# A change to a kernel

A Trainium2 kernel in Tile. Each change is traced through the code before it is run; then its result is given, and at the end why.

## The inputs

From the reference program:

~~~python
D_MODEL = 1024
BATCH = 1
SEQ = 1024
DEPTH = 1
GRID_W = 64
CTX_LEN = 256
D_MIX = D_MODEL
CONV_W = 4
CHUNK = 64
EPS = 1e-6
DA = D_MIX // 4
NH_A = 4
DH_A = DA // NH_A
DB = D_MIX // 2
HEAD_B = 64
NH_B = DB // HEAD_B
NG_B = 2
HPG_B = NH_B // NG_B
D_STATE = 64
DC = D_MIX - DA - DB
NB_C = 4
BW_C = DC // NB_C
RG_C = 8.0
D_FF = 4 * D_MODEL
SPLITS = (DA, DA, DA, DA, 2 * NH_A, 2 * NH_A, DB, DB, NG_B * D_STATE, NG_B * D_STATE, 2 * NH_B, DC, DC)
P_IN = sum(SPLITS)
kernel_name = "hybrid_mlstm_ssd_rglru_prefix_dit_block"
_first_inputs = setup_inputs
_narrow_inputs = setup_inputs
~~~

The reference program's inputs, by name, type and shape:

~~~text
x: float32 [1, 1024, 1024]
c: float32 [1, 1024]
ctx: float32 [1, 256, 1024]
c_ctx: float32 [1024]
w_ada: float32 [1, 1024, 6144]
b_ada: float32 [1, 6144]
g_mix: float32 [1, 1024]
w_in: float32 [1, 1024, 2848]
conv_a_w: float32 [1, 4, 512]
conv_a_b: float32 [1, 512]
b_ig: float32 [1, 2, 4]
b_fg: float32 [1, 2, 4]
g_head_a: float32 [1, 4, 64]
conv_b_w: float32 [1, 4, 768]
conv_b_b: float32 [1, 768]
dt_bias: float32 [1, 2, 8]
a_log: float32 [1, 2, 8]
d_skip: float32 [1, 8]
g_norm_b: float32 [1, 512]
conv_c_w: float32 [1, 4, 256]
conv_c_b: float32 [1, 256]
w_rg: float32 [1, 2, 2, 4, 64, 64]
b_rg: float32 [1, 2, 2, 256]
lam: float32 [1, 2, 256]
w_out: float32 [1, 1024, 1024]
g_mlp: float32 [1, 1024]
w_mlp1: float32 [1, 1024, 4096]
b_mlp1: float32 [1, 4096]
w_mlp2: float32 [1, 4096, 1024]
b_mlp2: float32 [1, 1024]
g_final: float32 [1024]
~~~

## The kernel

This version passes the check below. Parts that the changes do not touch are left out, as marked.

~~~python
from contextlib import ExitStack, contextmanager
import concourse.bass as bass
import concourse.tile as tile
from concourse import mybir
from concourse.masks import make_identity
F32 = mybir.dt.float32
F32R = mybir.dt.float32r
AF = mybir.ActivationFunctionType
ALU = mybir.AluOpType
AX = mybir.AxisListType
PSUM = bass.MemoryType.PSUM
DRAM = bass.MemoryType.DRAM
P = 128
D = 1024
KT = 8
NL = 1024
# ... lines 17 to 25 left out
PLAN = {'grp': 4.72, 'mb': (0.0, 3.08), 'ms': (39.34, 8.5), 'mo': 181.77, 'sb': (125.0, 1.31), 'ss': (148.5, 14.0), 'x0': 38.04, 'x1': 60.46, 'x2': 100.69, 'x3': 94.27, 'cT': 90.23, 'bT': 101.49, 'z0': 132.58, 'z1': 142.48, 'z2': 206.37, 'z3': 168.95, 'gr0': 192.38, 'gr1': 203.69, 'o0': 250.26, 'o1': 260.87}
def tok(c):
    return c * P if c < 8 else CO + (c - 8) * P
def body(nc, tc, a, out):
    V, S, G, T, SY = nc.vector, nc.scalar, nc.gpsimd, nc.tensor, nc.sync
    est = ExitStack()
    def pool(name, bufs=1, side=None, space=None):
        kw = {}
        if side is not None:
            kw["side"] = side
        if space is not None:
# ... lines 37 to 39 left out
    def mm(o, l, r, start=True, stop=True):
        return T.matmul(o, l, r, start=start, stop=stop)
    RS = [None] * 3
    def rstd(w, ss, n, scale):
        v, r, t = w[:, n:2 * n], w[:, 2 * n:3 * n], w[:, 3 * n:4 * n]
        V.tensor_scalar(out=v, in0=ss, scalar1=scale, scalar2=EPS, op0=ALU.mult, op1=ALU.add)
        if n <= 4:
            RS[0] = G.tensor_tensor(out=r, in0=v, in1=MHALF.broadcast_to([P, n]), op=ALU.pow)
            return r
        S.activation(out=t, in_=v, func=AF.Sqrt)
        V.reciprocal(out=r, in_=t)
        V.tensor_tensor(out=t, in0=r, in1=r, op=ALU.mult)
        V.tensor_tensor(out=t, in0=t, in1=v, op=ALU.mult)
        V.tensor_scalar(out=t, in0=t, scalar1=-0.5, scalar2=1.5, op0=ALU.mult, op1=ALU.add)
        V.tensor_tensor(out=r, in0=r, in1=t, op=ALU.mult)
# ... lines 55 to 85 left out
    V.tensor_copy(out=identR, in_=ident)
    ones = cst.tile([P, P], F32, name="ones")
    G.memset(ones, 1.0)
    V1 = cst.tile([P, 103], F32, name="V1")
    MHALF = V1[:, 102:103]
    G.memset(MHALF, -0.5)
    V2 = cst.tile([P, 72], F32, name="V2")
    SCL = cst.tile([P, KT, 32], F32, name="SCL")
    G.memset(SCL, 0.0)
# ... lines 95 to 115 left out
    with ExitStack() as st:
# ... lines 117 to 122 left out
        def rows(dst, r0, ap1d, n):
            SY.dma_start(out=dst[r0:r0 + n, :], in_=ap1d.rearrange("(r q) -> r q", q=P))
# ... lines 125 to 147 left out
        G.memset(GB, 0.0)
# ... lines 149 to 154 left out
        def vecs2_use():
# ... lines 156 to 159 left out
            mm(pv[:, 0:24], ones[0:1, :], ROW[0:1, :])
# ... lines 161 to 181 left out
        def modulate(gi, k, src):
# ... lines 183 to 191 left out
            (G if k % 2 else V).tensor_tensor(out=l, in0=xm, in1=h.bitcast(F32), op=ALU.subtract)
# ... lines 193 to 199 left out
        def ada_half(hf):
# ... lines 201 to 216 left out
            V.scalar_tensor_tensor(out=MODC[:, 1, c0:c0 + 4], in0=MODC[:, 1, c0:c0 + 4], scalar=1.0, in1=V1[:, c0:c0 + 4].unsqueeze(2).broadcast_to([P, 4, 2]),
# ... lines 218 to 244 left out
    class Ring:
        def __init__(self, po, n, cols, name, dt=F32):
            self.t = [po.tile([P, cols], dt, name=f"{name}{i}") for i in range(n)]
            self.i = 0
        def get(self, shape):
            t = self.t[self.i % len(self.t)]
            self.i += 1
            n = 1
            for s_ in shape[1:]:
                n *= s_
            v = t[0:shape[0], 0:n]
            if len(shape) == 3:
                v = v.rearrange("p (a b) -> p a b", a=shape[1])
            elif len(shape) == 4:
                v = v.rearrange("p (a b c) -> p a b c", a=shape[1], b=shape[2])
            return v
    mix = ExitStack()
    kq = mix.enter_context(pool("kq"))
    qT = [kq.tile([P, NL], F32, name=f"qT{j}") for j in range(2)]
    KV = kq.tile([P, 4, 1286], F32, name="KV")
    kT = [KV[:, j, :] for j in range(2)]
    vT = [KV[:, 2 + j, :] for j in range(2)]
    SAt = [kq.tile([P, 1040], F32, name=f"SA{j}") for j in range(2)]
    pmx = ExitStack()
    psm = pmx.enter_context(pool("psm", space=PSUM))
    pT = Ring(psm, 2, 512, "pst")
    pA, pB, pL = (Ring(psm, 1, 512, n_) for n_ in ("psa", "psb", "psl"))
    pAB = (pA, pB)
# ... lines 273 to 279 left out
    def wsplit(name, loads, n, split):
        hs, ls = [], []
        for h in range(2):
# ... lines 283 to 287 left out
            if split:
                G.memset(wh[:, :, 0:64].bitcast(F32), 0.0)
                G.memset(wl[:, :, 0:64].bitcast(F32), 0.0)
# ... lines 291 to 296 left out
            for ph, pl, pr in parts:
                S.activation(out=ph, in_=pr, func=AF.Copy)
                (V if split or name[0:2] == "xr" else G).tensor_tensor(out=pl, in0=pr, in1=ph.bitcast(F32), op=ALU.subtract)
# ... lines 300 to 302 left out
    def proj(name, col, segs, evac, gates=False):
# ... lines 304 to 314 left out
        for grp in ([(0,), (1, 2)] if len(segs) == 3 else [(0,), (1,)]):
# ... lines 316 to 325 left out
            with pri:
                for k in range(KT):
                    h, l = hs[k // 4][:, k % 4, 0:m], ls[k // 4][:, k % 4, 0:m]
                    for seg in grp:
                        mm(ps[seg], h, rhs_x(seg, 0, k), start=(k == 0), stop=False)
                        mm(ps[seg], h, rhs_x(seg, 1, k), start=False, stop=False)
                    for seg in grp:
                        mm(ps[seg], l, rhs_x(seg, 0, k), start=False, stop=(k == KT - 1))
# ... lines 334 to 337 left out
    def pads(xp):
        G.memset(xp[:, 0:2], 0.0)
        G.memset(xp[:, 1026:1028], 0.0)
        G.memset(xp[:, 1284:1286], 0.0)
# ... lines 342 to 353 left out
    def conv_feature(name, col, segs, cw, cb, xp, dest, act=False, twice=False):
        full = len(segs) == 3
        pads(xp)
        if act and full:
            G.memset(dest[:, 1024:1026], 0.0)
# ... lines 359 to 373 left out
    V.tensor_reduce(out=IB[0:64], in_=ident[0:64, 0:64].rearrange("p (a h) -> p h a", h=8), axis=AX.X, op=ALU.add)
    IRB = gp.tile([P, 4], F32, name="IRB")
    IRA = gp.tile([P, 4], F32, name="IRA")
    UP = slice(64, 128)
    V.tensor_reduce(out=IB[UP], in_=ident[UP, 64:128].rearrange("p (a h) -> p h a", h=8), axis=AX.X, op=ALU.add)
    V.tensor_reduce(out=IRB[UP], in_=ident[UP, 64:128].rearrange("p (a e) -> p e a", e=4), axis=AX.X, op=ALU.add)
    V.tensor_reduce(out=IRA[UP], in_=IB[UP].rearrange("p (j b) -> p j b", b=2), axis=AX.X, op=ALU.add)
    SEL = gp.tile([P, 8], F32, name="SEL")
    V.tensor_reduce(out=SEL[0:64, 0:2], in_=ident[0:64, 0:64].rearrange("p (a s r) -> p s a r", s=2, r=16), axis=AX.XY, op=ALU.add)
    V.tensor_reduce(out=SEL[UP, 2:4], in_=IB[UP].rearrange("p (g e) -> p g e", e=4), axis=AX.X, op=ALU.add)
    V.tensor_reduce(out=SEL[UP, 4:6], in_=IB[UP].rearrange("p (j b) -> p b j", b=2), axis=AX.X, op=ALU.add)
    SB_ = gp.tile([P, 2, 2, 64], F32R, name="SELB")
    SA_ = gp.tile([P, 2, 2, 64], F32R, name="SELA")
    G.memset(SA_.bitcast(F32), 0.0)
    G.memset(SB_.bitcast(F32), 0.0)
    for d in range(2):
        r = slice(64 + 32 * d, 96 + 32 * d)
        V.tensor_copy(out=SB_[r, d], in_=SEL[r, 2:4].unsqueeze(2).broadcast_to([32, 2, 64]))
        V.tensor_scalar(out=SA_[r, d], in0=SEL[r, 4:6].unsqueeze(2).broadcast_to([32, 2, 64]), scalar1=0.03125, scalar2=None, op0=ALU.mult)
    DSK = gp.tile([P, 4], F32, name="DSK")
    for q in range(2):
        V.tensor_copy(out=DSK[64 * q:64 * q + 64], in_=ROWB[64 * q:64 * q + 64, 0:8].rearrange("p (j q) -> p q j", q=2)[:, q])
    MK = [gp.tile([P, P], F32R, name=f"MK{d}") for d in range(2)]
    wA = gp.tile([P, 2, 10, 4], F32, name="wA")
    enA = gp.tile([P, 2, 10, 4], F32, name="enA")
    decA = gp.tile([P, 2, 10, 2], F32, name="decA")
# ... lines 400 to 403 left out
    for t in (TA, TB_):
        G.memset(t.bitcast(F32), 0.0)
# ... lines 406 to 410 left out
    def gate_math(GR, tri, g1, g2, g3, g4, LR, MR):
        tt = V.tensor_tensor
        TF, TB = tri[:, 0:128], tri[:, 128:256]
        G.affine_select(out=TF, in_=ones, pattern=[[1, P]], base=0, channel_multiplier=-1, compare_op=ALU.is_ge, fill=0.0)
        G.affine_select(out=TB, in_=ones, pattern=[[-1, P]], base=0, channel_multiplier=1, compare_op=ALU.is_ge, fill=0.0)
# ... lines 416 to 433 left out
        V.tensor_copy(out=GT[:, :, 0:48], in_=pg[:, 0:480].rearrange("p (c j) -> p c j", j=48))
# ... lines 435 to 437 left out
        U = sub(g2, 240, cdj, c=10, d=2)
# ... lines 439 to 447 left out
        V.tensor_copy(out=X, in_=GX[:, :, :, 4:16])
        V.tensor_scalar(out=X[:, :, :, 0:4], in0=X[:, :, :, 0:4], scalar1=-1.0, scalar2=None, op0=ALU.mult)
        S.activation(out=U, in_=X, func=AF.Abs)
        S.activation(out=Ea, in_=U, func=AF.Exp, scale=-1.0)
        V.tensor_scalar(out=U, in0=Ea, scalar1=1.0, scalar2=None, op0=ALU.add)
        S.activation(out=SP, in_=U, func=AF.Ln)
        V.tensor_scalar(out=Dd, in0=U, scalar1=-1.0, scalar2=None, op0=ALU.add)
        tt(out=Dd, in0=Ea, in1=Dd, op=ALU.subtract)
        V.reciprocal(out=U, in_=U)
        tt(out=Dd, in0=Dd, in1=U, op=ALU.mult)
        tt(out=SP, in0=SP, in1=Dd, op=ALU.add)
        flat = "p c d j -> p (c d j)"
        V.scalar_tensor_tensor(out=SP.rearrange(flat), in0=X.rearrange(flat), scalar=0.0, in1=SP.rearrange(flat), op0=ALU.max, op1=ALU.add)
        S.activation(out=nA, in_=ROWB[:, 8:24], func=AF.Exp)
        V.tensor_scalar(out=nA, in0=nA, scalar1=-1.0, scalar2=None, op0=ALU.mult)
        V.tensor_scalar(out=LD[:, :, :, 0:4], in0=SP[:, :, :, 0:4], scalar1=-1.0, scalar2=None, op0=ALU.mult)
        tt(out=LD[:, :, :, 4:12], in0=SP[:, :, :, 4:12], in1=nA.rearrange("p (d h) -> p d h", d=2).unsqueeze(1).broadcast_to([P, 10, 2, 8]), op=ALU.mult)
        V.tensor_copy(out=dtB.rearrange("p d c h -> p c d h"), in_=SP[:, :, :, 4:12])
        for dst, tms in ((BC, (TF, TB)), (BCc, TC), (SF, TS)):
            pc = pB.get([P, 512])
            for d, tm in enumerate(tms):
                mm(pc[:, d * 120:(d + 1) * 120], tm, LD[:, :, d, :])
            V.tensor_copy(out=dst.rearrange("p d c j -> p (d c j)"), in_=pc[:, 0:240])
        LT = tri[:, 768:1128].rearrange("p (c j) -> p c j", j=36)
        G.memset(LT, 0.0)
        for d in range(2):
            V.tensor_copy(out=LT[:, :, 32 * d:32 * d + 4], in_=LD[:, :, d, 0:4])
        for q in range(3):
            n = 4 if q < 2 else 2
            pl = pT.get([P, 512])
# ... lines 478 to 480 left out
        G.memset(MR[0:36, 0:1280], 0.0)
# ... lines 482 to 499 left out
        for d, r in ((0, 127), (1, 0)):
            sel = ident[:, r:r + 1].broadcast_to([P, P])
            mm(pe[:, d * 120:(d + 1) * 120], sel, BC[:, d])
            mm(pe[:, 240 + d * 40:280 + d * 40], sel, M[:, d])
        V.tensor_copy(out=BE.rearrange("p d c j -> p (d c j)"), in_=pe[:, 0:240])
        V.tensor_copy(out=ME.rearrange("p d c j -> p (d c j)"), in_=pe[:, 240:320])
        G.memset(MP, 0.0)
        V.tensor_copy(out=MP[:, 0, 9], in_=ME[:, 0, 8])
        V.tensor_copy(out=MP[:, 0, 0], in_=ME[:, 0, 9])
        V.tensor_copy(out=MP[:, 0, 1:8], in_=ME[:, 0, 0:7])
        V.tensor_copy(out=MP[:, 1, 0:9], in_=ME[:, 1, 1:10])
# ... lines 511 to 513 left out
        def split8(dst, base, w, src):
            dv = dst.rearrange("p c (d j) -> p d c j", d=2)
# ... lines 516 to 525 left out
        S.activation(out=L1, in_=L1, func=AF.Exp)
# ... lines 527 to 529 left out
        S.activation(out=wA, in_=L2, func=AF.Exp)
        tt(out=MP, in0=MP, in1=ME, op=ALU.subtract)
        tt(out=MP, in0=MP, in1=BE[:, :, :, 0:4], op=ALU.add)
        S.activation(out=MP, in_=MP, func=AF.Exp)
        MPj = MP.rearrange("p d c (j q) -> p d c j q", q=2)
        for q in range(2):
            V.tensor_copy(out=decA[64 * q:64 * q + 64], in_=MPj[64 * q:64 * q + 64, :, :, :, q])
        S.activation(out=enA, in_=M, func=AF.Exp, scale=-1.0)
        split8(TXB, 0, 8, cc[:, :, 0:8])
        V.tensor_scalar(out=tb, in0=cc, scalar1=-1.0, scalar2=None, op0=ALU.mult)
        V.tensor_scalar(out=wB, in0=dtB, scalar1=TINY, scalar2=None, op0=ALU.max)
        S.activation(out=wB, in_=wB, func=AF.Ln)
        tt(out=tb, in0=tb, in1=wB, op=ALU.add)
        split8(TXB, 16, 8, tb[:, :, 0:8])
        S.activation(out=tb, in_=cs, func=AF.Exp)
        split8(TRB, 0, 8, tb[:, :, 0:8])
        S.activation(out=wB, in_=SF[:, :, :, 4:12], func=AF.Exp)
# ... lines 547 to 549 left out
    def lam_prep():
# ... lines 551 to 553 left out
        S.activation(out=u, in_=lam, func=AF.Abs)
        S.activation(out=e, in_=u, func=AF.Exp, scale=-1.0)
        V.tensor_scalar(out=u, in0=e, scalar1=1.0, scalar2=None, op0=ALU.add)
        S.activation(out=l, in_=u, func=AF.Ln)
        V.tensor_scalar(out=w, in0=u, scalar1=-1.0, scalar2=None, op0=ALU.add)
        V.tensor_tensor(out=w, in0=e, in1=w, op=ALU.subtract)
        V.reciprocal(out=u, in_=u)
        V.tensor_tensor(out=w, in0=w, in1=u, op=ALU.mult)
        V.tensor_tensor(out=l, in0=l, in1=w, op=ALU.add)
        V.tensor_scalar(out=w, in0=lam, scalar1=-1.0, scalar2=0.0, op0=ALU.mult, op1=ALU.max)
        V.tensor_tensor(out=l, in0=l, in1=w, op=ALU.add)
        V.tensor_scalar(out=CP[:, 12:16], in0=l, scalar1=-8.0, scalar2=None, op0=ALU.mult)
        V.tensor_scalar(out=CP[:, 20:24], in0=l, scalar1=8.0, scalar2=None, op0=ALU.mult)
    WRG = SAt[0][:, 0:1024].rearrange("p (m q) -> p m q", q=P)
# ... lines 568 to 576 left out
    def rglru(ft, xc, sets, t):
        n = FEW
        for g in range(2):
            for d in range(2):
                bcol = V1[:, 34 + (d * 2 + g) * 2 + ft:35 + (d * 2 + g) * 2 + ft]
                for c0, w in ((0, 512), (512, 512), (1024, 258)):
                    ps = pT.get([P, w])
                    mm(ps, WRG[:, (d * 2 + g) * 2 + ft, :], xc[:, c0:c0 + w])
# ... lines 585 to 604 left out
        V.tensor_tensor(out=hc.rearrange("p (r c) -> p c r", c=64), in0=sets[0][0][:, 0:NL].rearrange("p (c r) -> p c r", r=16),
                        in1=sets[1][0][:, 0:NL].rearrange("p (c r) -> p c r", r=16), op=ALU.add)
        SY.dma_start(out=HCD[ft], in_=hc)
    def kqv(xps):
        for j in range(2):
            conv_feature(f"q{j}", C_Q + j * P, SEG_L, [46 + 4 * t + j for t in range(4)], 62 + j, xps[j], qT[j], twice=True)
        for j in range(2):
            conv_feature(f"k{j}", C_K + j * P, SEG_A, [46 + 4 * t + 2 + j for t in range(4)], 64 + j, xps[j], kT[j], twice=True)
        for j in range(2):
            plain_feature(f"v{j}", C_V + j * P, SEG_A, vT[j])
    class Sub(Ring):
        def __init__(self, tiles):
            self.t = tiles
            self.i = 0
    ada_pos = [0]
    GD = drp.tile([32, P], F32, name="GD")
    def ada_flush(r):
        pm = psx[:, 0:4]
        for i in range(4):
            mm(pm[:, i:i + 1], ACCA[:, i * P:(i + 1) * P], ones[:, 0:1])
        V.tensor_tensor(out=MODL[:, 4 * r:4 * r + 4], in0=pm, in1=V2[:, 4 * r:4 * r + 4], op=ALU.add)
    def ada_late(n):
        for _ in range(n):
            i = ada_pos[0]
            ada_pos[0] += 1
            r, k = i // KT, i % KT
            if k == 0 and 0 < r <= 8:
                ada_flush(r - 1)
                if r == 8:
                    V.scalar_tensor_tensor(out=MODL[:, 16:24], in0=MODL[:, 16:24], scalar=1.0, in1=V2[:, 32:40], op0=ALU.add, op1=ALU.mult)
                    T.transpose(psx[0:32, 0:P], MODL, ident)
                    S.activation(out=WX[0][0:32, 0:P], in_=psx[0:32, 0:P], func=AF.Copy)
                    SY.dma_start(out=GD, in_=WX[0][0:32, 0:P])
            if r >= 8:
                return
            t = radt.get([P, 512])
            SY.dma_start(out=t, in_=w_ada[k * P:(k + 1) * P, 2048 + 512 * r:2560 + 512 * r])
            if k == 0:
                V.tensor_scalar(out=ACCA, in0=t, scalar1=SCL[:, k, 0:1], scalar2=None, op0=ALU.mult)
            else:
                V.scalar_tensor_tensor(out=ACCA, in0=t, scalar=SCL[:, k, 0:1], in1=ACCA, op0=ALU.mult, op1=ALU.add)
    with ExitStack() as st:
        cp = st.enter_context(pool("cp"))
        radt = Ring(cp, 6, 512, "radt")
        t_ = [GR if i == 1 else cp.tile([P, 1284 if i % 8 else 1286], F32, name=f"cp{i}") for i in range(10)]
        pads(t_[0])
        def ev_gates(seg, ps):
            c0, c1 = (seg * 512, seg * 512 + 512) if seg < 2 else (1024, 1280)
            S.activation(out=GR[0:48, c0:c1], in_=ps, func=AF.Identity, bias=GB[0:48, 0:1])
        proj("gate", None, SEG_A, ev_gates, gates=True)
        G.memset(WRG, 0.0)
        for hb in range(2):
            SY.dma_start(out=WRG[64 * hb:64 * hb + 64, :, 64 * hb:64 * hb + 64],
                         in_=a["w_rg"][0].rearrange("d g (t hb) c e -> hb c (d g t) e", hb=2)[hb])
        lam_prep()
        rglru_feature(0, t_[0], t_[8])
        gate_math(GR, t_[2], t_[3], t_[4], t_[5], t_[6], t_[7], t_[9])
        sets = ((t_[1], t_[2], t_[3]), (t_[4], t_[5], t_[6]))
        rglru(0, t_[8], sets, t_[7])
        rglru_feature(1, t_[0], t_[9])
        rglru(1, t_[9], sets, t_[7])
        PD[0] = PD[0] + [pA.t[0], pB.t[0], pL.t[0]]
        kqv((t_[0], t_[8]))
        PD[0] = PD[0][0:2]
    grx.close()
    radt = Sub([WX[0]])
    abx = ExitStack()
    a2 = mix.enter_context(pool("a2"))
    ab = abx.enter_context(pool("ab", side="right"))
    bT = ab.tile([P, 1286], F32, name="bT")
    cT = ab.tile([P, NL], F32, name="cT")
    xp2 = ab.tile([P, 1286], F32, name="xp2")
    xq = ab.tile([P, 1286], F32, name="xq")
    r2 = Ring(a2, 4, 512, "r2")
    rsp = Sub([WX[0]])
    rzk = Sub([WX[1]])
    r4 = Ring(ab, 2, 1024, "r4")
    r1 = Ring(ab, 6, 260, "r1")
    r4b = Sub(r4.t + [xp2[:, 0:1024], xq[:, 0:1024]])
    rbd = Ring(a2, 2, 1024, "rbd", F32R)
    rbr = Ring(a2, 2, 512, "rbr", F32R)
    rcol = Ring(a2, 4, P, "rcol", F32R)
    rrow = Ring(ab, 1, P, "rrow")
    rst = Ring(ab, 2, 260, "rst")
    rden = Ring(ab, 2, 8, "rden")
    XB = yx.tile([P, 4096], F32, tag="yx", bufs=5, name="XB")
    SBt = XB[:, 0:2048].rearrange("p (c f) -> p c f", f=256)
    rxk = Sub([XB[:, 2048 + 512 * i:2560 + 512 * i] for i in range(2)])
    rxd = Sub([XB[:, 3072 + 512 * i:3584 + 512 * i] for i in range(2)])
    ORD = ([8, 9, 0, 1, 2, 3, 4, 5, 6, 7], [9, 8, 7, 6, 5, 4, 3, 2, 1, 0])
    KTD = drp.tile([10, P, 256], F32, name="KTD")
    VTD = drp.tile([10, P, 260], F32, name="VTD")
    XTD = drp.tile([10, P, 512], F32, name="XTD")
    BTD = drp.tile([10, P, P], F32, name="BTD")
    def kv_load(c):
        kt, vx = r1.get([P, 256]), r1.get([P, 260])
        SY.dma_start(out=kt, in_=KTD[c])
        SY.dma_start(out=vx, in_=VTD[c])
        return kt, vx.rearrange("p (h e) -> p h e", e=65)
    def kv_tok(c):
        pt = pT.get([P, 4, P])
        for j in range(2):
            T.transpose(pt[:, j, :], kT[j][:, tok(c):tok(c) + P], ident)
            T.transpose(pt[:, 2 + j, :], vT[j][:, tok(c):tok(c) + P], ident)
        kt = r1.get([P, 256])
        S.activation(out=kt, in_=pt[:, 0:2, :].rearrange("p j t -> p (j t)"), func=AF.Copy)
        vx = r1.get([P, 4, 65])
# ... lines 712 to 740 stand in the diff
                kt, vx = kv_tok(c)
# ... lines 742 to 748 stand in the diff
            G.memset(t.bitcast(F32), 0.0)
    def rows_cols(TXR, c, nh, IR, nr):
        px = pT.get([P, P])
        T.transpose(px, TXR[:, c, :].bitcast(F32), ident)
        col = [rcol.get([P, P]) for d in range(2)]
        row = rrow.get([P, P])
        for d in range(2):
            r = slice(32 * d, 32 * d + 32)
            S.activation(out=col[d][r], in_=px[r], func=AF.Identity, scale=SEL[r, 1:2], bias=SEL[r, 0:1])
        V.tensor_scalar(out=row[0:64], in0=px[0:64], scalar1=SEL[0:64, 0:1], scalar2=SEL[0:64, 1:2], op0=ALU.mult, op1=ALU.add)
        bd = rbd.get([P, nh, P])
        V.tensor_tensor(out=bd[0:64], in0=row[0:64].unsqueeze(1).broadcast_to([64, nh, P]), in1=IB[0:64, 0:nh].unsqueeze(2).broadcast_to([64, nh, P]), op=ALU.mult)
        br = rbr.get([P, nr, P])
        V.tensor_tensor(out=br[UP], in0=px[UP].unsqueeze(1).broadcast_to([64, nr, P]), in1=IR[UP, 0:nr].unsqueeze(2).broadcast_to([64, nr, P]), op=ALU.mult)
        return col, bd, br
    def expL(d, col, bd, h0, out, ring=pL):
        ps = ring.get([P, 4, P])
        mm(ps, col[d], bd[:, h0:h0 + 4, :], start=True, stop=False)
        mm(ps, identR, MK[d].unsqueeze(1).broadcast_to([P, 4, P]), start=False, stop=True)
        S.activation(out=out, in_=ps, func=AF.Exp)
    def hA(c):
        return [vT[j][:, c * P:c * P + P].rearrange("p (q e) -> p q e", q=2) for j in range(2)]
    def mlstm_chunk(c, kt, vx, cur):
# ... lines 772 to 780 stand in the diff
        for q in range(2):
            for d in range(2):
                e = E[:, 4 * d:4 * d + 4].rearrange("p (j q) t -> p q j t", q=2)[:, q]
                V.scalar_tensor_tensor(out=e, in0=sp_[q], scalar=0.03125, in1=e, op0=ALU.mult, op1=ALU.mult)
        pr = pL.get([P, 2, 2, P])
        for d in range(2):
            mm(pr[:, d], SA_[:, d], br)
        qp = r2.get([P, 2, 2, P])
        for j in range(2):
# ... lines 790 to 805 stand in the diff
            V.tensor_tensor(out=den[:, 4:8], in0=den[:, 4:8], in1=enA[:, d, c, :], op=ALU.max)
            V.reciprocal(out=den[:, 0:4], in_=den[:, 4:8])
            rb = den[:, 0:4].unsqueeze(2).broadcast_to([P, 4, 64])
            if d == 0:
                for j in range(2):
                    V.tensor_tensor(out=ha[j], in0=phv[:, 2 * j:2 * j + 2, 0:64], in1=rb[:, 2 * j:2 * j + 2], op=ALU.mult)
            else:
                V.tensor_tensor(out=hb, in0=phv[:, :, 0:64], in1=rb, op=ALU.mult)
        for j in range(2):
            G.tensor_tensor(out=ha[j], in0=ha[j], in1=hb[:, 2 * j:2 * j + 2], op=ALU.add)
            G.tensor_tensor(out=hb[:, 2 * j:2 * j + 2], in0=ha[j], in1=ha[j], op=ALU.mult)
        V.tensor_reduce(out=SSA[:, 4 * c:4 * c + 4], in_=hb, axis=AX.X, op=ALU.add)
    def mlstm_sweep():
        cur = None
        for i, c in enumerate(ORD[0]):
            with at(PLAN["ms"][0] + max(0, i - 2) * PLAN["ms"][1]):
                kt, vx = kv_load(c) if c else kv_tok(c)
                if c < 8:
                    mlstm_chunk(c, kt, vx, cur)
                if i < 9:
                    cur = mlstm_state(0, c, kt, vx, cur, run_state())
    def mlstm_out():
        rs = rstd(SSA, SSA[:, 0:32], 32, 1.0 / 64).rearrange("p (c h) -> p c h", h=4)
        for j in range(2):
            hv = vT[j][:, 0:1024].rearrange("p (c q e) -> p c q e", q=2, e=64)
            V.tensor_tensor(out=hv, in0=hv, in1=rs[:, :, 2 * j:2 * j + 2].unsqueeze(3).broadcast_to([P, 8, 2, 64]), op=ALU.mult)
            for i in range(2):
                pt = pT.get([P, 4, P])
                for c in range(4):
                    T.transpose(pt[:, c, :], vT[j][:, (4 * i + c) * P:(4 * i + c) * P + P], ident)
                S.activation(out=qT[j][:, i * 512:i * 512 + 512], in_=pt.rearrange("p c t -> p (c t)"), func=AF.Copy, scale=V1[:, 100 + j:101 + j])
    cvb = lambda j: [66 + 6 * t + j for t in range(4)]
    def ssd_features():
        rot = (xp2, xq, bT)
        for j in range(4):
            o = rot[j % 3]
            conv_feature(f"x{j}", C_XS + j * P, SEG_A, cvb(j), 90 + j, rot[(j + 1) % 3], o, True, True)
            SY.dma_start(out=XSD[j], in_=o[:, 0:FEW])
        conv_feature("cT", C_CS, SEG_L, cvb(5), 95, bT, cT, True, True)
        conv_feature("bT", C_BS, SEG_A, cvb(4), 94, xq, bT, True, True)
    def xk_load(c):
        t = rxk.get([P, 4, P])
        SY.dma_start(out=t, in_=XSD[:, :, tok(c):tok(c) + P].rearrange("j p t -> p j t"))
        return t
    def xt_load(c):
        t = rxd.get([P, 512])
        SY.dma_start(out=t, in_=XTD[c])
        return t.rearrange("p (h e) -> p h e", e=64)
    def xt_make(t):
        pt = pT.get([P, 4, P])
        for j in range(4):
            T.transpose(pt[:, j, :], t[:, j, :], ident)
        xt = rxd.get([P, 8, 64])
        S.activation(out=xt.rearrange("p h e -> p (h e)"), in_=pt.rearrange("p j t -> p (j t)"), func=AF.Copy)
        return xt
    def scaled(ring, pt, w, d, c):
        t = ring.get([P, 8, 64])
        V.tensor_tensor(out=t, in0=pt, in1=w[:, d, c, :].unsqueeze(2).broadcast_to([P, 8, 64]), op=ALU.mult)
        return t
    def ssd_bt(c):
        pb = pT.get([P, P])
        T.transpose(pb, bT[:, tok(c):tok(c) + P], ident)
        bt = r1.get([P, P])
        S.activation(out=bt, in_=pb, func=AF.Copy, scale=0.25)
        return bt
    def ssd_update(d, c, bt, xw, cur, dst):
        U = pT.get([P, 256])
        for g in range(2):
            mm(U[64 * g:64 * g + 64, :], bt[:, 64 * g:64 * g + 64], xw[:, 4 * g:4 * g + 4, :])
        if cur is None:
            V.tensor_copy(out=dst, in_=U)
        else:
            V.tensor_tensor(out=dst.rearrange("p (e q) -> p e q", q=64), in0=cur.rearrange("p (e q) -> p e q", q=64),
                            in1=decB[:, d, c, :].unsqueeze(2).broadcast_to([P, 4, 64]), op=ALU.mult)
            V.tensor_tensor(out=dst, in0=dst, in1=U, op=ALU.add)
        return dst
    def bt_load(c):
        bt = r1.get([P, P])
        SY.dma_start(out=bt, in_=BTD[c])
        return bt
    def ssd_back():
        cur = None
        for i, c in enumerate(ORD[1][:9]):
            with at(PLAN["sb"][0] + i * PLAN["sb"][1]):
                xt, bt = xt_make(xk_load(c)), ssd_bt(c)
                SY.dma_start(out=XTD[c], in_=xt.rearrange("p h e -> p (h e)"))
                SY.dma_start(out=BTD[c], in_=bt)
                n = ORD[1][i + 1]
                cur = ssd_update(1, c, bt, scaled(r2, xt, wB, 1, c), cur, SBt[:, n, :] if n < 8 else rst.get([P, 256]))
    YB = [KV[:, j, :] for j in range(4)]
    pL2 = Sub(pL.t + [psx])
    def ssd_chunk(c, xk, xt, cur, upd=None):
        t0 = c * P
        col, bd, br = rows_cols(TB_, c, 8, IRB, 4)
        W = [r4b.get([P, 8, P]) for d in range(2)]
        for g in range(2):
            w = [W[d][:, 4 * g:4 * g + 4, :] for d in range(2)]
            for d in range(2):
                expL(d, col, bd, 4 * g, w[d], pL2)
            G.tensor_tensor(out=w[0], in0=w[0], in1=w[1], op=ALU.add)
            cb = pAB[g].get([P, P])
            mm(cb, bT[64 * g:64 * g + 64, t0:t0 + P], cT[64 * g:64 * g + 64, t0:t0 + P])
            V.scalar_tensor_tensor(out=w[0], in0=w[0], scalar=0.25, in1=cb.unsqueeze(1).broadcast_to([P, 4, P]), op0=ALU.mult, op1=ALU.mult)
        CD = []
        for d in range(2):
            pr = pL2.get([P, 4, P])
            mm(pr, SB_[:, d], br)
            cd = r2.get([P, 4, P])
            V.tensor_tensor(out=cd, in0=pr, in1=cT[:, t0:t0 + P].unsqueeze(1).broadcast_to([P, 4, P]), op=ALU.mult)
# ... lines 915 to 926 stand in the diff
            e, gr, st_ = 2 * jj + q, slice(64 * g, 64 * g + 64), cur if d == 0 else SBt[:, c, :]
            return mm(py[g][64 * q:64 * q + 64, jj, :], st_[gr, 64 * e:64 * e + 64], CD[d][gr, e, :], start=False, stop=(jj == 1 and d == 0))
        last = batch([lambda g=g, jj=jj, q=q: intra(g, jj, q) for g in (1, 0) for jj in range(2) for q in range(2)])
        if upd is not None:
            with tc.issue_after(last.ins):
                nxt = upd()
        with tc.issue_after(last.ins):
            batch([lambda d=d, jj=jj, q=q, g=g: inter(d, jj, q, g) for d in (1, 0) for jj in range(2) for q in range(2) for g in range(2)])
        for j in range(4):
            V.scalar_tensor_tensor(out=yb[:, j, :], in0=xk[:, j, :], scalar=DSK[:, j:j + 1], in1=py[j // 2][:, j % 2, :], op0=ALU.mult, op1=ALU.add)
        return nxt if upd is not None else None
    def ssd_gate(c):
        yb = KV[:, :, c * P:c * P + P]
        zk = rzk.get([P, 4, P])
        SY.dma_start(out=zk, in_=ZD[:, :, c * P:c * P + P].rearrange("j p t -> p j t"))
        G.tensor_tensor(out=yb, in0=yb, in1=zk, op=ALU.mult)
        S.activation(out=zk, in_=yb, func=AF.Square)
        pn = pT.get([P, 8])
        for j in range(4):
            mm(pn[:, 0:1], zk[:, j, :], ones[:, 0:1], start=(j == 0), stop=(j == 3))
        V.tensor_copy(out=PR[:, c // 4, c % 4:c % 4 + 1], in_=pn[:, 0:1])
    def ssd_norm(i):
        rs = rstd(PR[:, i], PR[:, i, 0:4], 4, 1.0 / 8192)
        dg = rzk.get([P, 4, P])
        for c in range(4):
            V.tensor_scalar(out=dg[:, c, :], in0=ident, scalar1=rs[:, c:c + 1], scalar2=None, op0=ALU.mult)
        pr = pT.get([P, 512])
        mm(pr, ones, dg.rearrange("p c t -> p (c t)"))
        for j in range(4):
            xs = YB[j][:, i * 512:i * 512 + 512]
            V.scalar_tensor_tensor(out=xs, in0=xs, scalar=V1[:, 96 + j:97 + j], in1=pr, op0=ALU.mult, op1=ALU.mult)
    def ssd_sweep(fill):
        cur = None
        t0, dt = PLAN["ss"]
        for i, c in enumerate(ORD[0]):
            with at(t0 + max(0, i - 2) * dt):
                xk = xk_load(c) if c < 8 else None
                xt = xt_load(c) if c else xt_make(xk)
                upd = None
                if i < 9:
                    bt = bt_load(c) if c else ssd_bt(c)
                    xw, dst = scaled(r2, xt, wB, 0, c), rst.get([P, 256])
                    upd = lambda: ssd_update(0, c, bt, xw, cur, dst)
                nxt = ssd_chunk(c, xk, xt, cur, upd) if c < 8 else upd()
            cur = nxt
            if c % 2 == 0 and c < 8:
                fill.pop(0)()
            with at(t0 + max(0, i - 2) * dt + dt):
                if c < 8 and c >= 3:
                    ssd_gate(c - 3)
                if c == 6:
                    ssd_norm(0)
        with at(t0 + 8 * dt):
            for c in (5, 6, 7):
                ssd_gate(c)
            ssd_norm(1)
    def z_spill():
        for j in range(4):
            def ev(seg, ps, j=j):
                t = rsp.get([P, 512])
                S.activation(out=t, in_=ps, func=AF.Tanh, scale=0.5)
                V.scalar_tensor_tensor(out=t, in0=t, scalar=1.0, in1=ps, op0=ALU.add, op1=ALU.mult)
                SY.dma_start(out=ZD[j, :, seg * 512:seg * 512 + 512], in_=t)
            proj(f"z{j}", C_Z + j * P, SEG_L, ev)
    def gated(name, col, j, func, dst, src=None):
        def ev(seg, ps):
            t = rsp.get([P, 512])
            o = dst[:, seg * 512:seg * 512 + 512]
            if src is not None:
                SY.dma_start(out=o, in_=src[j, :, seg * 512:seg * 512 + 512])
                S.activation(out=t, in_=ps, func=AF.Square)
                V.tensor_scalar(out=t, in0=t, scalar1=0.044715, scalar2=1.0, op0=ALU.mult, op1=ALU.add)
                V.tensor_tensor(out=t, in0=t, in1=ps, op=ALU.mult)
                S.activation(out=t, in_=t, func=AF.Tanh, scale=0.7978845608028654)
                V.scalar_tensor_tensor(out=t, in0=t, scalar=1.0, in1=ps, op0=ALU.add, op1=ALU.mult)
                G.tensor_tensor(out=o, in0=o, in1=t, op=ALU.mult)
            else:
                S.activation(out=t, in_=ps, func=func, scale=0.5)
                V.scalar_tensor_tensor(out=o, in0=t, scalar=1.0, in1=o, op0=ALU.add, op1=ALU.mult)
        proj(f"{name}{j}", col + j * P, SEG_L, ev)
# ... lines 1007 to 1014 left out
    YC = [SAt[0], SAt[1]]
    ssd_sweep([lambda j=j: gated("gr", C_GR, j, AF.Gelu_apprx_tanh, YC[j], HCD) for j in range(2)] +
              [lambda j=j: gated("o", C_O, j, AF.Tanh, qT[j]) for j in range(2)])
    YALL = qT + YB + YC
# ... lines 1019 to 1024 left out
    def bcast_row(dst, src):
        SY.dma_start(out=dst, in_=src.unsqueeze(0).broadcast_to([P, src.shape[0]]))
# ... lines 1027 to 1033 left out
    def wo_prep(k, wh, wl):
        WH[k], WL[k] = wh, wl
        for h in range(2):
            c = slice(512 * h, 512 * h + 512)
# ... lines 1038 to 1046 left out
        S.activation(out=YH[i][:, k, :], in_=ys, func=AF.Copy)
        V.tensor_tensor(out=YL[i][:, k, :], in0=ys, in1=YH[i][:, k, :].bitcast(F32), op=ALU.subtract)
# ... lines 1049 to 1075 left out
    for h in range(2):
        bcast_row(WX[h], a["b_mlp2"][0, 512 * h:512 * h + 512])
        G.tensor_tensor(out=WX[h], in0=WX[h], in1=g2B[:, 512 * h:512 * h + 512], op=ALU.mult)
    pW = Sub(pA.t + pB.t + pL.t + [psx] + PD[0][:2])
    pso = {}
    def wo_mm(*parts):
        for th in parts:
            pso[th] = pW.get([P, 512])
        for n, k in enumerate(KO):
            for t, h in parts:
                i, tc_, c = t // 4, slice((t % 4) * P, (t % 4) * P + P), slice(512 * h, 512 * h + 512)
                mm(pso[t, h], YH[i][:, k, tc_], WH[k][:, c], start=(n == 0), stop=False)
                mm(pso[t, h], YL[i][:, k, tc_], WH[k][:, c], start=False, stop=False)
                mm(pso[t, h], YH[i][:, k, tc_], WL[k][:, c], start=False, stop=(n == 7))
    wo_mm((0, 0), (0, 1), (1, 0), (1, 1))
    XQ, X2T = [], {}
    def x2_store(t):
        for h in range(2):
            o = X2T[t][:, 512 * h:512 * h + 512]
            (V if t == 7 else G).tensor_tensor(out=o, in0=o, in1=WX[h], op=ALU.add)
        SY.dma_start(out=X2D[t], in_=X2T[t])
    def x2_tile(t):
        i = t // 4
        if t == 4:
            XQ.extend(yx.tile([P, KT, 512], F32, tag="yx", bufs=5, name=f"xq{j}") for j in range(2))
            for k in range(KT):
                G.tensor_tensor(out=XQ[1][:, k, :], in0=X2H[0][:, k, :].bitcast(F32), in1=X2L[0][:, k, :].bitcast(F32), op=ALU.add)
        tc_ = slice((t % 4) * P, (t % 4) * P + P)
# ... lines 1104 to 1107 left out
        for h in range(2):
            c = slice(512 * h, 512 * h + 512)
# ... lines 1110 to 1114 left out
        V.tensor_tensor(out=ss[:, 0:1], in0=ss[:, 4:5], in1=ss[:, 5:6], op=ALU.add)
        rs = rstd(ss, ss[:, 0:1], 1, 1.0 / D)
        V.tensor_scalar(out=xn, in0=xt_, scalar1=rs, scalar2=None, op0=ALU.mult)
        X2T[t] = xt_
        for g in range(2):
            pt = pT.get([P, 4, P])
# ... lines 1121 to 1155 left out
    def split(src, hi, lo, step=1024, e=None):
        for i in range(0, src.shape[1], step):
            c = slice(i, i + step)
# ... lines 1159 to 1163 left out
    def x_split(key, src, dst, e=None):
        hi, lo = units(dst)
# ... lines 1166 to 1175 left out
    def w1_load(fb, n, dst):
        i, k = int(n[0]) - 1, int(n[1]) - 1
        ld[0] = SY.dma_start(out=half(dst, 256), in_=w1[k * 512:(k + 1) * 512, fb * 512 + i * 256:fb * 512 + i * 256 + 256].rearrange("(k p) n -> p k n", p=P))
    def qop(q, o, x0, x1, op=ALU.subtract, e=None):
        RS[2] = (e or V).tensor_tensor(out=q[o], in0=q[x0], in1=q[x1], op=op)
    def op1(n):
# ... lines 1182 to 1192 left out
        if q == 6:
            e = G if n < 7 else V
# ... lines 1195 to 1204 left out
    def prod1(n):
# ... lines 1206 to 1208 left out
        for j in range(2):
            ps = pP.get([P, 512])
            c = slice(j * P, j * P + P)
            for k in range(4):
                mm(ps, ah[:, k, c], xh[:, k, :], start=(k == 0), stop=False)
                mm(ps, ah[:, k, c], xl[:, k, :], start=False, stop=False)
                e = mm(ps, al[:, k, c], xh[:, k, :], start=False, stop=(k == 3))
# ... lines 1216 to 1242 left out
    def t2_tile(t):
        tc_ = slice(t * P, t * P + P)
        o = half(t2, 512)[:, :, tc_]
        V.tensor_tensor(out=o, in0=half(uq22, 512)[:, :, tc_], in1=half(uq12, 512)[:, :, tc_], op=ALU.subtract)
        S.activation(out=t2h[:, :, tc_], in_=o, func=AF.Copy)
        e = V.tensor_tensor(out=t2l[:, :, tc_], in0=o, in1=t2h[:, :, tc_].bitcast(F32), op=ALU.subtract)
        z = half(uq11, 512)[:, :, tc_]
        V.tensor_tensor(out=z, in0=o, in1=z, op=ALU.subtract)
        return e
    def quad_sub(o, x0, x1):
        for i in range(0, 2048, 1024):
            G.tensor_tensor(out=o[:, i:i + 1024], in0=x0[:, i:i + 1024], in1=x1[:, i:i + 1024], op=ALU.subtract)
# ... lines 1255 to 1260 left out
    with tc.issue_after(p1_end.ins):
# ... lines 1262 to 1267 left out
    with tc.issue_after(ld0.ins):
        x2_store(6)
    with tc.issue_after(RS[0].ins), tc.issue_after(RS[1].ins):
# ... lines 1271 to 1279 left out
    x_split("22", uq22, OB22, G)
    YA = yx_tile(F32R, "ya")
    R1 += units(YA)
    with tc.issue_after(t2_end.ins):
        op1(4)
    prod1(3)
    with tc.issue_after(t2_end.ins):
# ... lines 1287 to 1297 left out
    def w2_scale(r):
        if 0 < r <= 32:
            SY.dma_start(out=W2S[(r - 1) * P:r * P, :], in_=w2b[(r - 1) % 3])
        if 0 <= r < 32:
            u = w2b[r % 3]
            SY.dma_start(out=u, in_=w2[r * P:(r + 1) * P, :])
            G.tensor_tensor(out=u, in0=u, in1=g2B, op=ALU.mult)
    for n in range(5, 56):
        prod1(n)
        op1(n + 4)
        with tc.issue_after(ld[0].ins):
# ... lines 1309 to 1324 left out
    def q_load(n, key, fbs, dst):
# ... lines 1326 to 1331 left out
        ld[0] = SY.dma_start(out=half(dst, 512), in_=src)
# ... lines 1333 to 1379 left out
    def mm3(ps, oa, ob, tc_, first, last):
        nk = oa[0].shape[1]
        for p in range(nk):
            mm(ps, oa[0][:, p, tc_], ob[0][:, p, :], start=(first and p == 0), stop=False)
            mm(ps, oa[1][:, p, tc_], ob[0][:, p, :], start=False, stop=False)
            mm(ps, oa[0][:, p, tc_], ob[1][:, p, :], start=False, stop=(last and p == nk - 1))
# ... lines 1386 to 1403 left out
    def prod2(b, m):
        q = ORDER[m]
        oa, ob = OA.pop(0), OB.pop(0)
        for t in range(4):
            ps = pP.get([P, 512])
            mm3(ps, oa, ob, slice(t * P, t * P + P), True, True)
# ... lines 1410 to 1415 left out
    with tc.issue_after(ld[0].ins):
# ... lines 1417 to 1423 left out
    for b in range(NBK):
        fin = b == NBK - 1
        for m in range(7):
            if m == 0 and not fin:
                with tc.issue_after(ld[0].ins):
# ... lines 1429 to 1463 left out
    for i in range(2):
        for t in range(4):
            tc_ = slice(t * P, t * P + P)
# ... lines 1467 to 1478 left out
            G.tensor_tensor(out=rs, in0=ss[:, 1:2], in1=MHALF, op=ALU.pow)
            for h in range(2):
                o, dst = cacc(i, h, t), out[0, (4 * i + t) * P:(4 * i + t + 1) * P, 512 * h:512 * h + 512]
# ... lines 1482 to 1487 left out
                SY.dma_start(out=dst, in_=o)
# ... lines 1489 to 1511 left out
~~~

## The check

Each version is built for the chip and then run in the instruction-level simulator with its race detector on. The run must end, and the outputs must be finite and agree with the reference within bounds. A version can fail by a data race, a semaphore race, a deadlock, NaN or inf, wrong values, a read of memory that it has not written, or a refusal by the build. The simulator fills memory that was never written with NaN and refuses most reads of bytes that still belong to an earlier tile. Tile gives a tile its slot at its first write; tiles of one tag take their slots in the order in which the code first writes them, while other ready work may be reordered; a deadlock over slots is found when the kernel is built. The race detector takes semaphore waits and drains, with what follows from them, as order. Queue order serves between TensorE's matmuls and transposes, except in the row-tile case below; on another engine it does not order a compute instruction's write after an earlier compute instruction's read, whatever the distance. It also counts as data races, when nothing orders them, two engines on one PSUM bank and 32-partition quadrant, reads included; two matmuls from different row tiles of one tiling mode into one bank and quadrant; and two Pool instructions in which different Q7 cores both read or both write the same 16 partitions, the cores being counted from each operand's start partition. A wait on an engine's compute instruction covers its earlier compute instructions. Most reads of SBUF or PSUM bytes last written under another tensor's name are refused, padding included.

## Change 1, to the kernel above

~~~diff
--- before.py
+++ after.py
@@ -712,29 +712,27 @@
         G.memset(vx[:, :, 64:65], 1.0)
         S.activation(out=vx[:, :, 0:64], in_=pt[:, 2:4, :].rearrange("p j (q e) -> p (j q) e", q=2), func=AF.Copy)
         return kt, vx
+    def batch(jobs):
+        first = jobs[0]()
+        with tc.issue_after(first.ins):
+            for job in jobs[1:]:
+                last = job()
+        return last
     def mlstm_state(d, c, kt, vx, cur, dst):
         wv = r1.get([P, 4, 65])
         V.tensor_tensor(out=wv, in0=vx, in1=wA[:, d, c, :].unsqueeze(2).broadcast_to([P, 4, 65]), op=ALU.mult)
-        U = pT.get([P, 260])
-        wf = wv.rearrange("p h e -> p (h e)")
+        U = pT.get([P, 2, 65])
+        batch([lambda j=j, q=q: mm(U[64 * q:64 * q + 64, j, :], kt[:, j * P + 64 * q:j * P + 64 * q + 64], wv[:, 2 * j + q, :]) for j in range(2) for q in range(2)])
         for j in range(2):
-            mm(U[:, j * 130:(j + 1) * 130], kt[:, j * P:(j + 1) * P], wf[:, j * 130:(j + 1) * 130])
-        for j in range(2):
-            for q in range(2):
-                r, cl = slice(64 * q, 64 * q + 64), slice(65 * q, 65 * q + 65)
-                us = U[r, j * 130 + 65 * q:j * 130 + 65 * q + 65]
-                if cur is None:
-                    V.tensor_copy(out=dst[j][r, cl], in_=us)
-                else:
-                    V.scalar_tensor_tensor(out=dst[j][r, cl], in0=cur[j][r, cl], scalar=decA[r, d, c, j:j + 1], in1=us, op0=ALU.mult, op1=ALU.add)
+            if cur is None:
+                V.tensor_copy(out=dst[j], in_=U[:, j, :])
+            else:
+                V.scalar_tensor_tensor(out=dst[j], in0=cur[j], scalar=decA[:, d, c, j:j + 1], in1=U[:, j, :], op0=ALU.mult, op1=ALU.add)
         return dst
     def run_state():
-        t = rst.get([P, 260])
-        G.memset(t, 0.0)
-        return [t[:, j * 130:j * 130 + 130] for j in range(2)]
+        t = rst.get([P, 2, 65])
+        return [t[:, j, :] for j in range(2)]
     def mlstm_back():
-        for j in range(2):
-            G.memset(SAt[j], 0.0)
         cur = None
         for i, c in enumerate(ORD[1][:9]):
             with at(PLAN["mb"][0] + i * PLAN["mb"][1]):
@@ -742,7 +740,7 @@
                 SY.dma_start(out=KTD[c], in_=kt)
                 SY.dma_start(out=VTD[c], in_=vx.rearrange("p h e -> p (h e)"))
                 n = ORD[1][i + 1]
-                dst = [SAt[j][:, n * 130:n * 130 + 130] for j in range(2)] if n < 8 else run_state()
+                dst = [SAt[j][:, n * 65:n * 65 + 65] for j in range(2)] if n < 8 else run_state()
                 cur = mlstm_state(1, c, kt, vx, cur, dst)
     def zero_pads():
         for t in rcol.t + rbd.t + rbr.t:
@@ -772,9 +770,7 @@
         t0 = c * P
         col, bd, br = rows_cols(TA, c, 4, IRA, 2)
         sp_ = [pAB[q].get([P, 2, P]) for q in range(2)]
-        for h in range(4):
-            hr = slice(64 * (h % 2), 64 * (h % 2) + 64)
-            mm(sp_[h % 2][:, h // 2, :], kT[h // 2][hr, t0:t0 + P], qT[h // 2][hr, t0:t0 + P])
+        batch([lambda j=j, q=q, hr=slice(64 * q, 64 * q + 64): mm(sp_[q][:, j, :], kT[j][hr, t0:t0 + P], qT[j][hr, t0:t0 + P]) for j in range(2) for q in range(2)])
         E = r4.get([P, 8, P])
         for d in range(2):
             expL(d, col, bd, 0, E[:, 4 * d:4 * d + 4])
@@ -790,16 +786,15 @@
             V.tensor_tensor(out=qp[:, :, j, :], in0=pr[:, :, j, :], in1=qT[j][:, t0:t0 + P].unsqueeze(1).broadcast_to([P, 2, P]), op=ALU.mult)
         hb = r1.get([P, 4, 64])
         ha = hA(c)
-        vf = vx.rearrange("p h e -> p (h e)")
+        PH = [pAB[d].get([P, 4, 65]) for d in range(2)]
+        def inter(d, j, q):
+            st_, r = cur[j] if d == 0 else SAt[j][:, c * 65:c * 65 + 65], slice(64 * q, 64 * q + 64)
+            return mm(PH[d][:, 2 * j + q, :], qp[r, d, j, :], st_[r], start=False, stop=(j == 1 and q == 1 - d))
+        last = batch([lambda d=d, h=h: mm(PH[d][:, h, :], E[:, 4 * d + h, :], vx[:, h, :], start=(h == 0), stop=False) for d in range(2) for h in range(4)])
+        with tc.issue_after(last.ins):
+            batch([lambda d=d, j=j, q=q ^ d: inter(d, j, q) for j in range(2) for q in range(2) for d in range(2)])
         for d in range(2):
-            ph = pAB[d].get([P, 260])
-            for j in range(2):
-                for q in range(2):
-                    h = 2 * j + q
-                    mm(ph[:, h * 65:h * 65 + 65], E[:, 4 * d + h, :], vf[:, h * 65:h * 65 + 65], start=(h == 0), stop=False)
-                st_ = cur[j] if d == 0 else SAt[j][:, c * 130:c * 130 + 130]
-                mm(ph[:, j * 130:j * 130 + 130], qp[:, d, j, :], st_, start=False, stop=(j == 1))
-            phv = ph.rearrange("p (h e) -> p h e", e=65)
+            phv = PH[d]
             den = rden.get([P, 8])
             V.tensor_copy(out=den[:, 0:4], in_=phv[:, :, 64])
             V.scalar_tensor_tensor(out=den[:, 4:8], in0=den[:, 0:4], scalar=-1.0, in1=den[:, 0:4], op0=ALU.mult, op1=ALU.max)
@@ -915,12 +910,6 @@
             CD.append(cd)
         yb = KV[:, :, t0:t0 + P]
         py = [pAB[g].get([P, 2, P]) for g in range(2)]
-        def batch(jobs):
-            first = jobs[0]()
-            with tc.issue_after(first.ins):
-                for job in jobs[1:]:
-                    last = job()
-            return last
         def intra(g, jj, q):
             return mm(py[g][64 * q:64 * q + 64, jj, :], xt[:, 4 * g + 2 * jj + q, :], W[0][:, 4 * g + 2 * jj + q, :], start=(jj == 0), stop=False)
         def inter(d, jj, q, g):
~~~

### Trace

1. The diff, hunk by hunk.
- Hunk 1: `batch` moves up. `U` becomes `[P, 2, 65]` in a `pT` bank, written by four 64-partition matmuls. States become `[P, 65]` per `j`. The memsets of `rst` and `SAt` are removed.
- Hunk 2: the `SAt` slice stride goes from 130 to 65.
- Hunk 3: the `sp_` matmuls (banks psa, psb) go through `batch`.
- Hunk 4: `PH[0]` lies in psa and `PH[1]` in psb, each `[P, 4, 65]`. There are eight intra matmuls, then eight `inter` matmuls with K=64 on partitions `r`.
- Hunk 5: the local `batch` in `ssd_chunk` is deleted.

2. `mlstm_state` values. The operand `kt[:, j*P+64*q : +64]` is `[128, 64]`, and `wv[:, 2*j+q, :]` is `[128, 65]`. The output is `U[64q:64q+64, j, :]`.
- (j0,q0): partitions 0-63, columns 0-64, head 0.
- (j0,q1): partitions 64-127, columns 0-64, head 1.
- (j1,q0): partitions 0-63, columns 65-129, head 2.
- (j1,q1): partitions 64-127, columns 65-129, head 3.

These are the diagonal blocks that the old code picked as `us`. All four contract over partitions 0-127, so they differ in column tile only. Each has `start=True, stop=True`. The Trainium skill, PSUM — Partial Sum Buffer, states that such a matmul clears bits and leaves data alone, so the j1 matmuls do not disturb the j0 results. The 130 fp32 columns fit the 512-column tile, and all 128 × 130 elements are written before VectorE reads `U[:, j, :]`.

3. State update. `scalar=decA[:, d, c, j:j+1]` is now taken over all partitions. `decA[64*q:64*q+64]` is written for both q in `gate_math`, so it is covered. The operands are one SBUF tensor, one PSUM tensor and one SBUF pointer scalar, all starting at partition 0, which is legal on VectorE.

4. Removed memsets: is anything read unwritten?
- `run_state` returns `rst` columns 0-64 and 65-129. Both are fully written as `dst[j]` before they serve as `cur[j]`.
- `mlstm_back` runs c = 9, 8, 7, ..., 1 with n = 8, 7, ..., 0. For i=0, n=8 gives `run_state()`. For i=1, n=7 writes `SAt[j][:, 455:520]`. For i=4, n=4 writes 260:325. For i=8, n=0 writes 0:65.
- `inter` reads `SAt[j][:, c*65:c*65+65]` for c = 0 to 7, which are the same ranges.
- `SAt[0]` columns 0-519 previously held `WRG`. They are overwritten under the same tile name, and Tile tracks the write after the `rglru` matmul reads, now against the VectorE write instead of the Pool memset.
- The later use as `YC` is filled by `SY.dma_start(out=o, in_=src[...])` for both segments before it is read.
- `ssd` asks `rst.get([P, 256])`. Columns 130-255 may never have been written by then, but `ssd_update` writes `dst` whole (copy, or multiply from `cur`) before reading it.

No uncovered read remains in the printed lines.

5. Ring `rst` in `mlstm_sweep`. It has two tiles that alternate, so `cur` and `dst` always differ. At c=0 (i=2), `cur` comes from c=9 and is not None. The `inter` reads of `cur` are traced before that tile is handed out again one trip later, so Tile's dependency tracking orders the rewrite.

6. Hunk 3. The order is (j0,q0), (j0,q1), (j1,q0), (j1,q1), as with the old h = 0 to 3. Bank `sp_[q]` receives only row tile `64q`, so psa sees rows 0-63 and psb sees rows 64-127. No bank mixes row tiles in this batch.

7. Intra batch. For d=0, h=0 has `start=True` and clears the bits of psa on all four quadrants. Then h=1 to 3 find clear bits at columns 65-259 and overwrite them. For d=1 the same happens in psb. `last` is the (d1,h3) matmul, and `issue_after(last.ins)` queues every `inter` behind it. The first of each bank is (d0,h0) or (d1,h0). For psb, h=1 to 3 carry only an edge to (d0,h0), plus the same-tile tracking that the old loop had. The wait for VectorE's reads of `sp_[1]` now falls on (d1,h0), a tracked write after a read.

8. `inter` values. `qp[r, d, j, :]` is `[64, 128]` and `st_[r]` is `[64, 65]`, both starting at partition 64q. The output is head 2j+q. The old block-diagonal state gave exactly this product, since the off-diagonal blocks were zero. The arithmetic is unchanged.

9. `inter` order, with loop q and effective q' = q ^ d bound as the default argument.

| # | j | q | d | row tile | bank | head | columns |
|---|---|---|---|---|---|---|---|
| 1 | 0 | 0 | 0 | rows 0 | psa | 0 | 0-64 |
| 2 | 0 | 0 | 1 | rows 64 | psb | 1 | 65-129 |
| 3 | 0 | 1 | 0 | rows 64 | psa | 1 | 65-129 |
| 4 | 0 | 1 | 1 | rows 0 | psb | 0 | 0-64 |
| 5 | 1 | 0 | 0 | rows 0 | psa | 2 | 130-194 |
| 6 | 1 | 0 | 1 | rows 64 | psb | 3 | 195-259 |
| 7 | 1 | 1 | 0 | rows 64 | psa | 3 | 195-259 |
| 8 | 1 | 1 | 1 | rows 0 | psb | 2 | 130-194 |

The flag `stop=(j == 1 and q == 1 - d)` falls on #7 for psa and #8 for psb, the last write to each bank.

10. Do different row tiles write one bank? Every output `PH[d][:, 2*j+q, :]` spans partitions 0-127, so all four quadrants. Bank psa is written by #1 (rows 0-63), #3 (rows 64-127), #5 (rows 0-63) and #7 (rows 64-127). All use K=64 and M=128, one tiling mode. Bank psb has the same mix. The Trainium skill, PSUM — Partial Sum Buffer, states that two row tiles may not access one bank together, that software must synchronise them, and that disjoint columns do not help. The check counts this case as a data race and excludes row tiles from queue order.

11. Does anything order #1 and #3 by a semaphore? Both `batch` and `issue_after` add NoSync edges, which give queue order only. Tile gives two TensorE instructions queue order only. #3 may wait on VectorE for `qp[64:128, 0, 0, :]` and `cur[0]`, but those writers do not follow #1. `qp` depends on `pr`, and `cur` on the previous `U`, both produced before the `inter` matmuls. Between #1 and #3 stands only #2. It shares the row tile of #3 and writes psb, but it carries no wait for the completion of #1. The XOR separates neighbours in a pair, yet each bank still sees both row tiles with no drain between them.

12. Comparison with `ssd_chunk`. There `gr = slice(64*g, 64*g+64)` and the output is `py[g]`, so each bank has one row tile, and q picks only a column tile. In the new `inter`, the bank follows d while the row tile follows q'. The two forms are not alike.

13. Remaining places. After hunk 5, `batch` resolves to the outer definition with the same body. `phv = PH[d]` has the shape that the `den` and `ha` code expects. PSUM and SBUF use do not grow.

14. Weighing. Values, coverage of reads and accumulation flags hold in steps 2 to 9. The fault is the pair #1 and #3 in psa, repeated in psb. Every ordering of these eight matmuls puts both row tiles into each bank, so it does not depend on the schedule. It is met at the first `mlstm_chunk`, c=0. The forecast is a data race reported as a PSUM bank conflict between row tiles.

Verdict before the run: it fails with a data race (chance of passing: 17 in 100).

### Result

The version failed with a data race.

~~~text
PsumBankConflict: PSUM bank conflict (core 0): PE WRITE(psa0_563) and the earlier PE WRITE(psa0_563) both use PSUM bank 5, partitions 0-31, and nothing orders them: the earlier instruction is PE instruction #1091 and engine PE is only synchronized with PE instructions through #1075. PSUM collision: two Tensor Engine matmuls from different row tiles (stationary operands at SBUF partitions 0 and 64, tiling mode 64x128) write the same PSUM bank quadrant (partitions 0-127 and 0-127) without ordering. The PE array runs different row tiles of one tiling mode concurrently; on trn2 this is NRT error 1004 (PSUM_COLLISION) at 4 or more fp32 columns per matmul and silently wrong sums at 1-2 columns.
Prior Instruction I-1946 :  PE Matmult wait:S[DVE_49]>=331 out=[dt.float32@psa0_563_set:[[512, 128], [1, 65]]] in=[dt.float32@rst0_1728_set:[[260, 64], [1, 65]], dt.float32@r20_1707_set:[[512, 64], [1, 128]]] start_tensor_calc=False stop_tensor_calc=False tile_size=(64, 128) tile_position=(0, 0) 
Current Instruction I-1948 :  PE Matmult out=[dt.float32@psa0_563_set+65:[[512, 128], [1, 65]]] in=[dt.float32@rst0_1728_set+16640:[[260, 64], [1, 65]], dt.float32@r20_1707_set+32768:[[512, 64], [1, 128]]] start_tensor_calc=False stop_tensor_calc=False tile_size=(64, 128) tile_position=(64, 0) 
~~~

## Trying a fix

Steps 10 and 11 found this fault. I-1946 and I-1948 are rows #1 and #3, writing `psa0_563` at columns 0 and 65 from stationary partitions 0 and 64. The wait reaches only PE #1075, not #1091. Each bank must receive inter matmuls from one row tile.

~~~diff
--- before.py
+++ after.py
@@ -787,24 +787,25 @@
         hb = r1.get([P, 4, 64])
         ha = hA(c)
-        PH = [pAB[d].get([P, 4, 65]) for d in range(2)]
+        PH = [pAB[q].get([P, 2, 2, 65]) for q in range(2)]
         def inter(d, j, q):
             st_, r = cur[j] if d == 0 else SAt[j][:, c * 65:c * 65 + 65], slice(64 * q, 64 * q + 64)
-            return mm(PH[d][:, 2 * j + q, :], qp[r, d, j, :], st_[r], start=False, stop=(j == 1 and q == 1 - d))
-        last = batch([lambda d=d, h=h: mm(PH[d][:, h, :], E[:, 4 * d + h, :], vx[:, h, :], start=(h == 0), stop=False) for d in range(2) for h in range(4)])
+            return mm(PH[q][:, d, j, :], qp[r, d, j, :], st_[r], start=False, stop=(j == 1 and d == 1))
+        last = batch([lambda d=d, h=h: mm(PH[h % 2][:, d, h // 2, :], E[:, 4 * d + h, :], vx[:, h, :], start=(d == 0 and h < 2), stop=False) for d in range(2) for h in range(4)])
         with tc.issue_after(last.ins):
-            batch([lambda d=d, j=j, q=q ^ d: inter(d, j, q) for j in range(2) for q in range(2) for d in range(2)])
+            batch([lambda d=d, j=j, q=q: inter(d, j, q) for j in range(2) for d in range(2) for q in range(2)])
         for d in range(2):
-            phv = PH[d]
             den = rden.get([P, 8])
-            V.tensor_copy(out=den[:, 0:4], in_=phv[:, :, 64])
+            dq = den[:, 0:4].rearrange("p (j q) -> p q j", q=2)
+            for q in range(2):
+                V.tensor_copy(out=dq[:, q], in_=PH[q][:, d, :, 64])
             V.scalar_tensor_tensor(out=den[:, 4:8], in0=den[:, 0:4], scalar=-1.0, in1=den[:, 0:4], op0=ALU.mult, op1=ALU.max)
             V.tensor_tensor(out=den[:, 4:8], in0=den[:, 4:8], in1=enA[:, d, c, :], op=ALU.max)
             V.reciprocal(out=den[:, 0:4], in_=den[:, 4:8])
-            rb = den[:, 0:4].unsqueeze(2).broadcast_to([P, 4, 64])
             if d == 0:
-                for j in range(2):
-                    V.tensor_tensor(out=ha[j], in0=phv[:, 2 * j:2 * j + 2, 0:64], in1=rb[:, 2 * j:2 * j + 2], op=ALU.mult)
+                ho = KV[:, 2:4, t0:t0 + P].rearrange("p j (q e) -> p q j e", q=2)
             else:
-                V.tensor_tensor(out=hb, in0=phv[:, :, 0:64], in1=rb, op=ALU.mult)
+                ho = hb.rearrange("p (j q) e -> p q j e", q=2)
+            for q in range(2):
+                V.tensor_tensor(out=ho[:, q], in0=PH[q][:, d, :, 0:64], in1=dq[:, q].unsqueeze(2).broadcast_to([P, 2, 64]), op=ALU.mult)
         for j in range(2):
             G.tensor_tensor(out=ha[j], in0=ha[j], in1=hb[:, 2 * j:2 * j + 2], op=ALU.add)
~~~

Bank `q` now takes inter matmuls only from row tile `64 * q`, as `sp_[q]` already does. Each bank still uses 260 of 512 columns, with one opening `start` and one closing `stop`. The strided head views restore the order `2 * j + q`, and no storage is added. Remaining risks are an unsupported view, or another ordering fault among the half-array matmuls that this stop hid; a pass is likely. Chance of passing: 85 in 100.

The patched version passed the check.

The run confirms that one row tile per bank removes the conflict and that the regrouped views give correct values; the patched version was not run on a chip. The patch cures the fault and keeps the compact state and the K=64 matmuls. One row tile per bank is a choice and not a must: a semaphore wait or a drain between the two row tiles would also have ordered them. It gives up reading the d=0 results while d=1 matmuls still write, since each bank now holds both, and adds three VectorE instructions per chunk. No other printed place needs mending.

## Why change 1 failed

The rule stands in the message and in the Trainium skill, PSUM — Partial Sum Buffer: different row tiles may not write one bank at once, and software must synchronise them. The earlier kernel avoided it by contracting `qp[:, d, j, :]` over all 128 partitions against a zero-padded block-diagonal state. A chip would be harmed where such matmuls overlap: the page and the message give error 1004 from 4 fp32 columns up, and these write 65 (not run on a chip).

The trace in hindsight. Steps 9 to 11 decided it, and step 12 already described the layout that the patched version takes over: one row tile per bank. Step 11 left open whether #3 waits on VectorE; the message shows no wait on it. The psb pair named in steps 10 and 14 was not reported, and the patched version no longer has it. The chunk, c=0 in step 14, is likely but not named. Step 4 limited itself to the printed lines; the patched version keeps those memsets removed and passes.

To carry over. When a full-height matmul is split into matmuls on fewer partitions, here K=64, list the row tile and PSUM bank of each one, and check that no bank and quadrant receives two row tiles of one tiling mode without a semaphore wait or a drain that orders them. Interleaving the issue order or adding NoSync edges does not supply that order.
